# A change to a kernel

A Trainium2 kernel in Tile. Each change is traced through the code before it is run; then its result is given, and at the end why.

## The inputs

From the reference program:

~~~python
D_MODEL = 1024
BATCH = 1
SEQ = 256
DEPTH = 2
N_MIXERS = 2
N_NSA_LAYERS = (DEPTH + 1) // 2
N_DIFF_LAYERS = DEPTH // 2
HEAD_DIM = 64
ROPE_DIM = HEAD_DIM // 4
ROPE_THETA = 500000.0
NSA_HEADS = D_MODEL // HEAD_DIM
NSA_GROUPS = 4
NSA_HPG = NSA_HEADS // NSA_GROUPS
CMP_BLOCK = 32
CMP_STRIDE = 16
CMP_HIDDEN = 2 * HEAD_DIM
SEL_BLOCK = 64
SEL_TOPK = 16
WINDOW = 512
NSA_Q_CHUNK = 64
NSA_Q_W = NSA_HEADS * HEAD_DIM
NSA_KV_W = NSA_GROUPS * HEAD_DIM
NSA_IN = NSA_Q_W + 6 * NSA_KV_W + 3 * NSA_HEADS
DIFF_HEADS = D_MODEL // (2 * HEAD_DIM)
DIFF_V_DIM = 2 * HEAD_DIM
DIFF_W = DIFF_HEADS * 2 * HEAD_DIM
DIFF_IN = 3 * DIFF_W
ATT_BLOCK = 128
D_FF = 4 * D_MODEL
EPS = 1e-6
NEG_INF = -1e30
SEL_FORCE = 1e6
kernel_name = "hybrid_nsa_diffattn_adaln_trunk"
~~~

The reference program's inputs, by name, type and shape:

~~~text
x: float32 [1, 256, 1024]
c: float32 [1, 1024]
positions: int32 [1, 256]
ln_mix_g: float32 [2, 1024]
ln_mlp_g: float32 [2, 1024]
w_ada: float32 [2, 1024, 6144]
b_ada: float32 [2, 6144]
w_mlp_in: float32 [2, 1024, 4096]
w_mlp_out: float32 [2, 4096, 1024]
nsa_w_in: float32 [1, 1024, 2608]
nsa_b_gate: float32 [1, 48]
nsa_q_gain: float32 [1, 64]
nsa_k_gain: float32 [1, 3, 64]
nsa_pe_k: float32 [1, 32, 64]
nsa_w_ck1: float32 [1, 2048, 128]
nsa_w_ck2: float32 [1, 128, 64]
nsa_pe_v: float32 [1, 32, 64]
nsa_w_cv1: float32 [1, 2048, 128]
nsa_w_cv2: float32 [1, 128, 64]
nsa_w_out: float32 [1, 1024, 1024]
diff_w_in: float32 [1, 1024, 3072]
diff_q_gain: float32 [1, 64]
diff_k_gain: float32 [1, 64]
diff_lq1: float32 [1, 64]
diff_lk1: float32 [1, 64]
diff_lq2: float32 [1, 64]
diff_lk2: float32 [1, 64]
diff_subln_g: float32 [1, 128]
diff_w_out: float32 [1, 1024, 1024]
~~~

## The kernel

This version passes the check below.

~~~python
import math
from contextlib import ExitStack
import concourse.bass as bass
import concourse.tile as tile
from concourse import mybir
from concourse._compat import with_exitstack
F32 = mybir.dt.float32
F32R = mybir.dt.float32r
I32 = mybir.dt.int32
AF = mybir.ActivationFunctionType
ALU = mybir.AluOpType
AX = mybir.AxisListType
PSUM = bass.MemoryType.PSUM
P = 128
D = 1024
KT = D // P
S = 256
DFF = 4096
EPS = 1e-6
NEG = -1e30
LAM_INIT = 0.8 - 0.6 * math.exp(-0.3 * 1)
RND = 12582912.0
INV2PI = 0.15915494309189535
PI2 = (6.28125, 0.0019350051879882812, 3.0199157663446334e-07)
HALF_PI = 1.5707963267948966
@with_exitstack
def body(ctx: ExitStack, tc: tile.TileContext, a):
    nc = tc.nc
    vec, act, pool, pe = nc.vector, nc.scalar, nc.gpsimd, nc.tensor
    cp = ctx.enter_context(tc.tile_pool(name="cp", bufs=1))
    wp = ctx.enter_context(tc.tile_pool(name="wp", bufs=1))
    tp = ctx.enter_context(tc.tile_pool(name="tp", bufs=1))
    ap_ = ctx.enter_context(tc.tile_pool(name="ap", bufs=1))
    sp = ctx.enter_context(tc.tile_pool(name="sp", bufs=1))
    pp = ctx.enter_context(tc.tile_pool(name="pp", bufs=1, space=PSUM))
    def bank(tag="tr"):
        return pp.tile([P, 512], F32, name=tag, tag=tag, bufs={"acc": 4, "sc": 2, "tr": 2}[tag])
    def tmp():
        return tp.tile([P, 1024], F32, name="t", tag="t", bufs=4)
    def q4():
        return ap_.tile([P, 4, S], F32, name="q4", tag="q4", bufs=3)
    def z4():
        return ap_.tile([P, 4, S], F32R, name="z4", tag="z4", bufs=4)
    def small(shape, name, bufs=3, dt=F32):
        return sp.tile(shape, dt, name=name, tag=name, bufs=bufs)
    def split(h, l, src):
        act.copy(h, src)
        vec.tensor_tensor(l, src, h.bitcast(F32), op=ALU.subtract)
    def mm3(out, x, w, start, stop):
        pe.matmul(out, x[0], w[0], start=start, stop=False, skip_group_check=True)
        pe.matmul(out, x[0], w[1], start=False, stop=False, skip_group_check=True)
        pe.matmul(out, x[1], w[0], start=False, stop=stop, skip_group_check=True)
    RAW, LOOK = 4, 3
    items, units = [], []
    pos = {"dma": 0, "unit": 0, "use": 0}
    deferred = []
    def k4(r):
        return r.rearrange("p (k n) -> p k n", k=4)
    def plan(srcs, n):
        it = {"src": srcs, "n": n}
        items.append(it)
        ids = []
        for c in range(0, n, 1024):
            ids.append(len(units))
            units.append((len(items) - 1, "w", c, min(n, c + 1024)))
        return ids
    def plan_ada(l, c0, w, fin):
        kk = 2048 // w
        st = {"w": w}
        for k in range(0, KT, kk):
            src = a["w_ada"][l, k * P : (k + kk) * P, c0 : c0 + w].rearrange("(k p) n -> p k n", p=P)
            items.append({"src": [(lambda r, kk=kk: r.rearrange("p (k n) -> p k n", k=kk), src)], "n": 2048})
            for j in range(kk):
                units.append((len(items) - 1, "a", st, k + j, j * w, fin if k + j == KT - 1 else None))
    def plan_ada_pe(srcs, fin):
        for kh in range(2):
            items.append({"src": srcs(kh), "n": 2048})
        units.append((len(items) - 2, "p", fin))
    def plan_first(j):
        def srcs(kh):
            return [((lambda r, e=e: k4(r)[:, :, 256 * e : 256 * e + 256]),
                     a["w_ada"][0, 512 * kh : 512 * kh + 512, c0 : c0 + 256].rearrange("(k p) n -> p k n", p=P))
                    for e, c0 in enumerate((256 * j, D + 256 * j))]
        def fin(acc):
            cs = ada_cols(acc, 4)
            set_shift(0, 0, 2 * j, cs[:, 0:2])
            set_scale(0, 0, 2 * j, cs[:, 2:4])
        plan_ada_pe(srcs, fin)
    done = {}
    def issue(n):
        while pos["dma"] < min(len(items), n):
            it = items[pos["dma"]]
            pos["dma"] += 1
            it["raw"] = wp.tile([P, 2048], F32, name="wr", tag="wr", bufs=RAW)
            for f, src in it["src"]:
                nc.sync.dma_start(f(it["raw"]), src)
    def do_unit():
        u = pos["unit"]
        pos["unit"] += 1
        i = units[u][0]
        issue(i + RAW)
        r = items[i]["raw"]
        if units[u][1] == "w":
            _, _, c, e = units[u]
            h = wp.tile([P, 1024], F32R, name="wh", tag="wh", bufs=LOOK + 1)[:, 0 : e - c]
            l = wp.tile([P, 1024], F32R, name="wl", tag="wl", bufs=LOOK + 1)[:, 0 : e - c]
            split(h, l, r[:, c:e])
            done[u] = (h, l)
        elif units[u][1] == "p":
            fin = units[u][2]
            ps = bank()
            for k in (4, 5, 6, 7, 0, 1, 2, 3):
                c = k % 4
                pe.matmul(ps[32 * c : 32 * c + 32, :], condz[:, k], k4(items[i + k // 4]["raw"])[:, c], start=k >= 4,
                          stop=k < 4, skip_group_check=True, tile_position=(0, 32 * c))
            acc = tp.tile([P, 1024], F32, name="acc", tag="acc", bufs=2)[:, 0:512]
            act.copy(acc, ps)
            fin(acc)
        else:
            _, _, st, k, c, fin = units[u]
            w = st["w"]
            if k == 0:
                st["acc"] = tp.tile([P, 1024], F32, name="acc", tag="acc", bufs=2)[:, 0:w]
                vec.tensor_scalar(st["acc"], r[:, c : c + w], cond[:, 0:1], None, op0=ALU.mult)
            else:
                vec.scalar_tensor_tensor(st["acc"], r[:, c : c + w], cond[:, k : k + 1], st["acc"], op0=ALU.mult,
                                         op1=ALU.add)
            if fin is not None:
                fin(st["acc"])
    def run_deferred(force=False):
        while deferred and (force or deferred[0][0] <= pos["use"]):
            deferred.pop(0)[1]()
    def use(u):
        pos["use"] += 1
        ahead = 0
        for v in range(u, len(units)):
            if units[v][1] == "w":
                ahead += 1
                if ahead > LOOK - 1:
                    break
            while pos["unit"] <= v:
                do_unit()
        run_deferred()
        h, l = done.pop(u)
        return lambda c, w: (h[:, c : c + w], l[:, c : c + w])
    def weave(side, fill):
        for n in side:
            for _ in range(n or 0):
                next(fill, None)
        for _ in fill:
            pass
    def chain(*gens):
        for g in gens:
            yield from g
    ident = cp.tile([P, P], F32, name="ident")
    consts = cp.tile([P, 384 + 8 + 34], F32, name="consts")
    stage = [small([P, 512], "qn", 2) for _ in range(2)]
    c_rows = stage[0][0:8, 0:P]
    posi = stage[0][0:2, P : 2 * P].bitcast(I32)
    posf = stage[0][0:2, 2 * P : 3 * P]
    brows = stage[1][:, 0:P]
    NR = 44
    rows = stage[1][0:NR, P : 2 * P]
    nc.scalar.dma_start(c_rows, a["c"].rearrange("o (k p) -> (o k) p", p=P))
    nc.sync.dma_start(ident, a["consts"][:, 0:128])
    xt = cp.tile([P, 2, D], F32, name="xt")
    xv = a["x"].rearrange("o (t p) d -> p (o t) d", p=P)
    for t in range(2):
        nc.sync.dma_start(xt[:, t], xv[:, t])
    for r0, n, src in ((0, 96, a["b_ada"].rearrange("l (j p) -> (l j) p", p=P)),
                       (96, 16, a["ln_mix_g"].rearrange("l (k p) -> (l k) p", p=P)),
                       (112, 16, a["ln_mlp_g"].rearrange("l (k p) -> (l k) p", p=P))):
        nc.sync.dma_start(brows[r0 : r0 + n, :], src)
    nc.scalar.dma_start(posi, a["positions"].rearrange("o (t p) -> (o t) p", p=P))
    nc.scalar.dma_start(consts, a["consts"][:, 128:])
    cmask = consts[:, 0:256]
    bdones = consts[:, 256:384]
    invf = consts[:, 384:392]
    mcmp = consts[:, 392:424].rearrange("p (t c) -> p t c", t=2)
    rowm = consts[:, 424:426]
    onesP = cp.tile([P, P], F32, name="onesP")
    vec.memset(onesP, 1.0)
    kz = ap_.tile([P, 8, 2, S], F32, name="kz", tag="kz")
    vt = ap_.tile([P, 2, D], F32, name="vt", tag="vt")
    def rsqrt_mean(ss, w, shape, name):
        m, r, t = (small(shape, name + c) for c in "mrt")
        vec.tensor_scalar(m, ss, 1.0 / w, EPS, op0=ALU.mult, op1=ALU.add)
        act.activation(t, m, AF.Ln)
        act.activation(r, t, AF.Exp, scale=-0.5)
        vec.tensor_tensor(t, r, r, op=ALU.mult)
        vec.tensor_tensor(t, t, m, op=ALU.mult)
        vec.tensor_scalar(t, t, -0.5, 1.5, op0=ALU.mult, op1=ALU.add)
        vec.tensor_tensor(r, r, t, op=ALU.mult)
        return r
    vec.tensor_copy(posf, posi)
    cps = bank()
    pe.transpose(cps[:, 0:2], posf, ident[0:2, 0:2])
    pe.transpose(cps[:, 2:10], c_rows, ident[0:8, 0:8])
    pcol = small([P, 2], "pcol", 1)
    vec.tensor_copy(pcol, cps[:, 0:2])
    ccol = small([P, 8], "ccol", 1)
    vec.tensor_copy(ccol, cps[:, 2:10])
    ang = small([P, 2, 8], "ang", 1)
    for t in range(2):
        vec.tensor_scalar(ang[:, t], invf, pcol[:, t : t + 1], None, op0=ALU.mult)
    kk = small([P, 2, 8], "kk", 1)
    vec.tensor_scalar(kk, ang, INV2PI, RND, op0=ALU.mult, op1=ALU.add)
    vec.tensor_scalar(kk, kk, RND, None, op0=ALU.subtract)
    for c in PI2:
        vec.scalar_tensor_tensor(ang, kk, -c, ang, op0=ALU.mult, op1=ALU.add)
    aab = small([P, 2, 8], "aab", 1)
    vec.tensor_scalar(aab, ang, -1.0, None, op0=ALU.mult)
    vec.tensor_tensor(aab, aab, ang, op=ALU.max)
    vec.tensor_scalar(aab, aab, -1.0, HALF_PI, op0=ALU.mult, op1=ALU.add)
    trig = small([P, 2, 2, 8], "trig", 1)
    act.activation(trig[:, 0], aab, AF.Sin)
    sin_i = act.activation(trig[:, 1], ang, AF.Sin)
    ctx.enter_context(tc.issue_after(sin_i.ins))
    ld_i = act.preload_act_table_set("natural_log_exp_and_others")
    ctx.enter_context(tc.issue_after(ld_i.ins))
    cex = small([P, 8], "cex", 1)
    act.activation(cex, ccol, AF.Exp, scale=-1.0)
    vec.tensor_scalar(cex, cex, 1.0, None, op0=ALU.add)
    vec.reciprocal(cex, cex)
    cond = cp.tile([P, 8], F32, name="cond")
    vec.tensor_tensor(cond, ccol, cex, op=ALU.mult)
    condz = cp.tile([P, 8, 32], F32, name="condz")
    vec.memset(condz, 0.0)
    vec.tensor_copy(condz[:, :, 0], cond)
    modA, modB = {}, {}
    for l in range(2):
        for m in range(2):
            modA[l, m] = cp.tile([P, 8], F32, name=f"mA{l}{m}")
            modB[l, m] = cp.tile([P, 8], F32, name=f"mB{l}{m}")
    gates_row = {}
    def ada_cols(acc, n):
        bk = bank().rearrange("p (b c) -> p b c", c=64)
        for b in range(n):
            pe.matmul(bk[:, b], acc[:, b * P : (b + 1) * P], onesP[:, 0:64], start=True, stop=True)
        return bk[:, 0:n, 0]
    def set_shift(l, m, k0, cs):
        n = cs.shape[1]
        b0 = 48 * l + 24 * m + k0
        vec.tensor_tensor(modB[l, m][:, k0 : k0 + n], cs, bcol[:, b0 : b0 + n], op=ALU.add)
    def set_scale(l, m, k0, cs):
        n = cs.shape[1]
        b0 = 48 * l + 24 * m + 8 + k0
        c0 = 96 + 16 * m + 8 * l + k0
        A = modA[l, m][:, k0 : k0 + n]
        vec.tensor_tensor(A, cs, bcol[:, b0 : b0 + n], op=ALU.add)
        vec.scalar_tensor_tensor(A, A, 1.0, bcol[:, c0 : c0 + n], op0=ALU.add, op1=ALU.mult)
    def fin_shift(l, m):
        return lambda acc: set_shift(l, m, 0, ada_cols(acc, 8))
    def fin_scale(l, m):
        return lambda acc: set_scale(l, m, 0, ada_cols(acc, 8))
    def gate_bias(l, m):
        g = cp.tile([P, D], F32, name="g", tag="g", bufs=1)
        c0 = (2 + 3 * m) * D
        nc.gpsimd.dma_start(g, a["b_ada"][l : l + 1, c0 : c0 + D].to_broadcast([P, D]))
        return g
    def gate_half(g, n, acc):
        bk = bank()
        pe.matmul(bk, onesP, acc, start=True, stop=True)
        ns = slice(n * 512, (n + 1) * 512)
        vec.tensor_tensor(g[:, ns], bk, g[:, ns], op=ALU.add)
    def fin_gate(l, m):
        def f(acc):
            g = gate_bias(l, m)
            for n in range(2):
                gate_half(g, n, acc[:, n * 512 : (n + 1) * 512])
            gates_row[l, m] = g
        return f
    def plan_part_pe(l, m, j):
        g = {}
        def srcs(n):
            c0 = (3 * m + j) * D + 512 * n
            return lambda kh: [(k4, a["w_ada"][l, 512 * kh : 512 * kh + 512, c0 : c0 + 512]
                                .rearrange("(k p) n -> p k n", p=P))]
        def fin(n):
            def f(acc):
                if j < 2:
                    (set_shift, set_scale)[j](l, m, 4 * n, ada_cols(acc, 4))
                    return
                if n == 0:
                    g[0] = gate_bias(l, m)
                gate_half(g[0], n, acc)
                gates_row[l, m] = g[0]
            return f
        for n in range(2):
            plan_ada_pe(srcs(n), fin(n))
    def plan_part(l, m, j):
        fin = (fin_shift(l, m), fin_scale(l, m), fin_gate(l, m))[j]
        plan_ada(l, (3 * m + j) * D, 1024, fin)
    w_in = a["nsa_w_in"].rearrange("o (k p) n -> p (o k) n", p=P)
    w_dif = a["diff_w_in"].rearrange("o (k p) n -> p (o k) n", p=P)
    w_no = a["nsa_w_out"].rearrange("o (f h i d) n -> (o f) h d i n", f=2, h=2, i=4)
    w_do = a["diff_w_out"].rearrange("o (f i p) n -> p (o f) i n", f=2, i=4)
    def plan_rows(src3, c0):
        return [u for kh in range(2) for u in plan([(k4, src3[:, 4 * kh : 4 * kh + 4, c0 : c0 + 512])], 2048)]
    def plan_nsa_out(f, n):
        return plan([((lambda r, h=h: k4(r[64 * h : 64 * h + 64])), w_no[f, h, :, :, n * 512 : (n + 1) * 512])
                     for h in range(2)], 2048)
    def plan_diff_out(f, n):
        return plan([(k4, w_do[:, f, :, n * 512 : (n + 1) * 512])], 2048)
    U = {}
    for j in range(4):
        plan_first(j)
        for k in (2 * j, 2 * j + 1):
            U["kv", k] = plan([(lambda r: r[:, 0:1584], w_in[:, k, 1024:2608])], 1584)
    U["q", 0] = plan_rows(w_in, 0)
    U["q", 1] = plan_rows(w_in, 512)
    plan_part_pe(0, 0, 2)
    U["o", 0] = plan_nsa_out(0, 0) + plan_nsa_out(0, 1)
    plan_part_pe(0, 1, 0)
    plan_part_pe(0, 1, 1)
    U["o", 1] = plan_nsa_out(1, 0) + plan_nsa_out(1, 1)
    def plan_mlp(l, extra):
        w1 = a["w_mlp_in"][l].rearrange("(k p) n -> p k n", p=P)
        w2 = a["w_mlp_out"][l].rearrange("(f p) n -> p f n", p=P)
        NB = DFF // 512
        def up(b):
            for f2 in range(2):
                c0 = b * 512 + f2 * 256
                U["up", l, b, f2] = plan([(lambda r: r.rearrange("p (k n) -> p k n", k=8), w1[:, :, c0 : c0 + 256])],
                                         2048)
        def down(b):
            for n in range(2):
                U["dn", l, b, n] = plan([(k4, w2[:, 4 * b : 4 * b + 4, n * 512 : (n + 1) * 512])], 2048)
        up(0)
        for b in range(1, NB):
            up(b)
            if extra:
                plan_part(*extra.pop(0))
            down(b - 1)
        down(NB - 1)
    plan_mlp(0, [(0, 1, 2), (1, 0, 0), (1, 0, 1), (1, 1, 0)])
    for j, nm in enumerate(("k", "q", "v", "k", "q", "v")):
        U["d" + nm, j // 3] = plan_rows(w_dif, {"q": 0, "k": 1024, "v": 2048}[nm] + 512 * (j // 3))
    U["do", 0] = plan_diff_out(0, 0) + plan_diff_out(0, 1)
    plan_part(1, 0, 2)
    plan_part(1, 1, 1)
    U["do", 1] = plan_diff_out(1, 0) + plan_diff_out(1, 1)
    plan_mlp(1, [(1, 1, 2)])
    def norm_rows(t):
        xh = tmp()
        ss = small([P, 1], "lnss")
        act.activation(xh, xt[:, t], AF.Square, accum_out=ss)
        r = rsqrt_mean(ss, D, [P, 1], "ln")
        act.mul(xh, xt[:, t], r)
        return xh
    bcol = cp.tile([P, P], F32, name="bcol")
    cps = bank()
    pe.transpose(cps[:, 0:P], brows, ident)
    vec.tensor_copy(bcol, cps[:, 0:P])
    hh = ap_.tile([P, KT, S], F32R, name="hh", tag="hh")
    hl = ap_.tile([P, KT, S], F32R, name="hl", tag="hl")
    hf4 = [tmp().rearrange("p (k s) -> p k s", k=4) for _ in range(2)]
    for t in range(2):
        xh = norm_rows(t)
        for q in range(2):
            bk = bank()
            for j in range(4):
                k = 4 * q + j
                pe.transpose(bk[:, j * P : (j + 1) * P], xh[:, k * P : (k + 1) * P], ident)
            act.copy(hf4[q][:, :, t * P : (t + 1) * P], bk.rearrange("p (j s) -> p j s", j=4))
    issue(RAW)
    vec.memset(rows, 0.0)
    for r0, n, src in (
        (0, 16, a["nsa_pe_k"].rearrange("o (m r) d -> (o m) (r d)", r=2)),
        (16, 16, a["nsa_pe_v"].rearrange("o (m r) d -> (o m) (r d)", r=2)),
        (32, 1, a["diff_subln_g"]),
    ):
        nc.gpsimd.dma_start(rows[r0 : r0 + n, :], src)
    for r0, n, src in ((33, 1, a["nsa_q_gain"]), (34, 3, a["nsa_k_gain"].rearrange("o j d -> (o j) d")),
                       (37, 1, a["diff_q_gain"]), (38, 1, a["diff_k_gain"])):
        nc.gpsimd.dma_start(rows[r0 : r0 + n, :].rearrange("p (h d) -> p h d", h=2),
                            src[:, None, :].to_broadcast([n, 2, 64]))
    nc.gpsimd.dma_start(rows[39:40, 0:48], a["nsa_b_gate"])
    for j, n in enumerate(("diff_lq1", "diff_lq2", "diff_lk1", "diff_lk2")):
        nc.gpsimd.dma_start(rows[40 + j : 41 + j, 0:64], a[n])
    b_kc, b_vc, b_ks = bank("acc"), bank("acc"), bank("acc")
    b_m = [bank("acc"), bank("sc")]
    b_v = [bank("sc"), bank("tr")]
    for k in range(KT):
        if k % 2 == 0:
            while pos["unit"] < U["kv", k][0]:
                do_unit()
            run_deferred(True)
        hk = hf4[k // 4][:, k % 4]
        act.activation(hk, hk, AF.Identity, scale=modA[0, 0][:, k : k + 1], bias=modB[0, 0][:, k : k + 1])
        split(hh[:, k], hl[:, k], hk)
        while pos["unit"] <= U["kv", k][1]:
            do_unit()
        wu = [done.pop(u) for u in U["kv", k]]
        def w_(c, n):
            return tuple(z[:, c % 1024 : c % 1024 + n] for z in wu[c // 1024])
        st, sp_ = k == 0, k == KT - 1
        x_ = hh[:, k], hl[:, k]
        for bk, c0 in ((b_kc, 0), (b_vc, 256)):
            for m in range(2):
                mm3(bk[:, m * S : (m + 1) * S], w_(c0 + m * P, P), x_, st and m == 0, sp_)
        for t in range(2):
            ts = slice(t * P, (t + 1) * P)
            x_ = hh[:, k, ts], hl[:, k, ts]
            mm3(b_ks[:, t * 256 : t * 256 + 256], x_, w_(512, 256), st and t == 0, sp_)
            mm3(b_m[t][:, 0:256], x_, w_(768, 256), st, sp_)
            mm3(b_m[t][:, 256:512], x_, w_(1024, 256), False, sp_)
            mm3(b_v[t][:, 0:304], x_, w_(1280, 304), st, sp_)
    cols = cp.tile([P, NR], F32, name="cols")
    cps = bank()
    pe.transpose(cps[:, 0:NR], rows, ident[0:NR, 0:NR])
    vec.tensor_copy(cols, cps[:, 0:NR])
    gps = bank()
    for j, r in enumerate((33, 35, 36, 37, 38, 39)):
        n = 48 if r == 39 else 16
        pe.matmul(gps[:, 16 * j : 16 * j + n], ident[0:NR, r : r + 1].to_broadcast([NR, P]), rows[:, 0:n],
                  start=True, stop=True)
    gbg = cp.tile([P, 128], F32, name="gbg")
    vec.tensor_copy(gbg, gps[:, 0:128])
    gr = gbg[:, 0:80].rearrange("p (j d) -> p j d", j=5)
    bg = gbg[:, 80:128]
    pe2 = (cols[:, 0:16], cols[:, 16:32])
    gq_full, gk0 = cols[:, 33:34], cols[:, 34:35]
    subg = small([P, 1], "subg", 1)
    vec.tensor_scalar(subg, cols[:, 32:33], 1.0 - LAM_INIT, None, op0=ALU.mult)
    grot = cp.tile([P, 5], F32, name="grot")
    for j, cidx in enumerate((33, 35, 36, 37, 38)):
        vec.tensor_copy(grot[:, j : j + 1], cols[:, cidx : cidx + 1])
    vec.memset(grot[0:16, :], 1.0)
    vec.memset(grot[64:80, :], 1.0)
    csg = cp.tile([P, 5, 2, 2, 2, 8], F32, name="csg")
    for j in range(5):
        for cs in range(2):
            for t in range(2):
                vec.tensor_tensor(csg[:, j, cs, t], trig[:, cs, t][:, None, :].to_broadcast([P, 2, 8]),
                                  gr[:, j].rearrange("p (r f) -> p r f", r=2), op=ALU.mult)
    lp = small([64, 2], "lp", 1)
    vec.tensor_tensor(lp, cols[0:64, 40:42], cols[0:64, 42:44], op=ALU.mult)
    lps = bank()
    pe.matmul(lps[:, 0:2], onesP[0:64, :], lp, start=True, stop=True)
    le = small([P, 2], "le", 1)
    act.activation(le, lps[:, 0:2], AF.Exp)
    nlam = cp.tile([P, 1], F32, name="nlam")
    vec.tensor_tensor(nlam, le[:, 0:1], le[:, 1:2], op=ALU.subtract)
    vec.tensor_scalar(nlam, nlam, LAM_INIT, -1.0, op0=ALU.add, op1=ALU.mult)
    def rope(q, j, t, nh):
        q2 = q[:, :, 0:16].rearrange("p h (r f) -> p h r f", r=2)
        A = small([P, 8, 2, 8], "ropeA", 1)[:, 0:nh]
        B = small([P, 8, 2, 8], "ropeB", 1)[:, 0:nh]
        for o, cs in ((A, 0), (B, 1)):
            vec.tensor_tensor(o, q2, csg[:, j, cs, t][:, None, :, :].to_broadcast([P, nh, 2, 8]), op=ALU.mult)
        vec.tensor_tensor(q[:, :, 0:8], A[:, :, 0], B[:, :, 1], op=ALU.subtract)
        vec.tensor_tensor(q[:, :, 8:16], A[:, :, 1], B[:, :, 0], op=ALU.add)
    def head_norms(blocks, j, nh, finish, perm=False, plain=None, fill=1):
        n = nh * 64
        rs, qs = [], []
        for b in blocks:
            sq = tmp()[:, 0:n]
            act.activation(sq, b, AF.Square)
            ss = small([P, 8], "hns")[:, 0:nh]
            vec.reduce_sum(ss, sq.rearrange("p (h d) -> p h d", d=64), axis=AX.X)
            rs.append(rsqrt_mean(ss, 64, [P, nh], f"hn{nh}"))
        yield fill
        for b, r in zip(blocks, rs):
            q = small([P, 512], "qn", 2)[:, 0:n]
            qh, src = (z.rearrange("p (h d) -> p h d", d=64) for z in (q, b))
            if perm:
                for h in range(2):
                    vec.tensor_tensor(qh.rearrange("p (i h) d -> p h i d", h=2)[:, h], src[:, 4 * h : 4 * h + 4],
                                      r[:, 4 * h : 4 * h + 4, None].to_broadcast([P, 4, 64]), op=ALU.mult)
            else:
                vec.tensor_tensor(qh, src, r[:, :, None].to_broadcast([P, nh, 64]), op=ALU.mult)
            qs.append(q)
        yield fill
        if plain is not None:
            for t, q in enumerate(qs):
                bk = bank()
                for i in range(n // P):
                    pe.transpose(bk[:, i * P : (i + 1) * P], q[:, i * P : (i + 1) * P], ident)
                plain(t, bk)
        for t, q in enumerate(qs):
            rope(q.rearrange("p (h d) -> p h d", d=64), j, t, nh)
        yield fill
        for t, q in enumerate(qs):
            bk = bank()
            for i in range(n // P):
                pe.transpose(bk[:, i * P : (i + 1) * P], q[:, i * P : (i + 1) * P], ident)
            finish(t, bk)
    def to_kz(j, h0, nh):
        def f(t, bk):
            for ab in range(2):
                ps_ = slice(64 * ab, 64 * ab + 64)
                vec.tensor_scalar(kz[ps_, h0 : h0 + nh, ab, t * P : (t + 1) * P],
                                  bk[ps_, 0 : nh * P].rearrange("p (g s) -> p g s", g=nh), grot[ps_, j : j + 1], None,
                                  op0=ALU.mult)
        return f
    def to_q4(dst, gain):
        def f(t, bk):
            act.activation(dst[:, :, t * P : (t + 1) * P], bk.rearrange("p (i s) -> p i s", i=4), AF.Copy, scale=gain)
        return f
    def proj_rows(us):
        bks = [bank("acc") for _ in range(2)]
        def steps():
            for e, u in enumerate(us):
                w = use(u)
                for k2 in range(2):
                    k = 2 * e + k2
                    for t in range(2):
                        ts = slice(t * P, (t + 1) * P)
                        mm3(bks[t], (hh[:, k, ts], hl[:, k, ts]), w(k2 * 512, 512), k == 0, k == KT - 1)
                yield
        return bks, steps()
    vcp = vt[:, :, 512:1024].rearrange("p t (g i d) -> p t g i d", g=2, i=4)
    gates = cp.tile([P, 2, 16, 3], F32, name="gates")
    gcmp = cp.tile([P, 2, 16], F32, name="gcmp")
    kcbd = cp.tile([P, 2, 2, 16], F32, name="kcbd")
    pool.memset(kz, 0.0)
    pool.memset(kcbd, 0.0)
    kc2 = []
    for bk in (b_kc, b_vc):
        c2 = tmp()[:, 0:512].rearrange("p (g j) -> p g j", g=4)
        for gp in range(2):
            for h in range(2):
                for par in range(2):
                    src = bk[64 * h : 64 * h + 64, gp * S : gp * S + S].rearrange("p (j r) -> p r j", r=2)[:, par]
                    (act.copy if par else vec.tensor_copy)(c2[64 * par : 64 * par + 64, 2 * gp + h], src)
        kc2.append(c2)
    for br in range(2):
        for t in range(2):
            vps = b_m[t][:, 0:256] if br == 0 else b_v[t][:, 0:256]
            act.copy(vt[:, t, 256 * br : 256 * br + 256], vps)
    def kv_post():
        yield from head_norms([b_ks[:, 0:256], b_ks[:, 256:512]], 1, 4, to_kz(1, 0, 2))
        yield from head_norms([b_m[0][:, 256:512], b_m[1][:, 256:512]], 2, 4, to_kz(2, 2, 2))
        for t in range(2):
            gz = small([P, 48], "gz", 2)
            vec.tensor_tensor(gz, b_v[t][:, 256:304], bg, op=ALU.add)
            act.activation(gz, gz, AF.Exp, scale=-1.0)
            vec.tensor_scalar(gz, gz, 1.0, None, op0=ALU.add)
            vec.reciprocal(gates[:, t].rearrange("p h j -> p (h j)"), gz)
            vec.tensor_scalar(gcmp[:, t], gates[:, t, :, 0], rowm[:, t : t + 1], None, op0=ALU.mult)
        yield 0
    def compress():
        hid, w2 = [], []
        hbs = []
        for kv, w1n, w2n in ((0, "nsa_w_ck1", "nsa_w_ck2"), (1, "nsa_w_cv1", "nsa_w_cv2")):
            z = tmp()[:, 0:960].rearrange("p (m g c) -> p m g c", m=16, g=4)
            for mh in range(2):
                for g in range(4):
                    vec.tensor_tensor(z[:, 8 * mh : 8 * mh + 8, g],
                                      kc2[kv][:, g, 8 * mh : 8 * mh + 120].rearrange("p (c m) -> p m c", m=8),
                                      pe2[kv][:, 8 * mh : 8 * mh + 8][:, :, None].to_broadcast([P, 8, 15]), op=ALU.add)
            hb = bank()
            for m in range(16):
                pe.matmul(hb[:, 0:60], w1c[2 * kv + m // 8][:, m % 8], z[:, m].rearrange("p g c -> p (g c)"), start=m == 0, stop=m == 15)
            hbs.append(hb)
            yield 0
        for kv in range(2):
            hb = hbs[kv]
            he = small([P, 60], "he", 2)
            act.activation(he, hb[:, 0:60], AF.Exp, scale=-1.0)
            vec.tensor_scalar(he, he, 1.0, None, op0=ALU.add)
            vec.reciprocal(he, he)
            hd = small([P, 4, 15], "hid", 2)
            vec.tensor_tensor(hd.rearrange("p g c -> p (g c)"), hb[:, 0:60], he, op=ALU.mult)
            hid.append(hd)
        yield 1
        kb = bank()
        for h in range(2):
            pe.matmul(kb[64 * h : 64 * h + 64, 0:30], w2c[0], hid[0].rearrange("p (gp h) c -> p h gp c", h=2)[:, h],
                      start=True, stop=True)
        sq = small([P, 30], "csq", 1)
        act.activation(sq, kb[:, 0:30], AF.Square)
        hp = [tmp() for _ in range(2)]
        for gp in range(2):
            pool.memset(hp[gp], 0.0)
            for g2 in range(2):
                for i in range(4):
                    o0 = (4 * g2 + i) * P + 32 * i + 16 * g2
                    vec.tensor_copy(hp[gp][:, o0 : o0 + 15], hid[1][:, 2 * gp + g2])
        yield 1
        sb = bank()
        pe.matmul(sb[:, 0:30], bdones, sq, start=True, stop=True)
        rr = rsqrt_mean(sb[:, 0:30], 64, [P, 30], "cr")
        for h in range(2):
            ps_ = slice(64 * h, 64 * h + 64)
            vec.scalar_tensor_tensor(kcbd[ps_, :, h, 0:15], kb[ps_, 0:30].rearrange("p (g c) -> p g c", g=2),
                                     gk0[ps_], rr[ps_].rearrange("p (g c) -> p g c", g=2), op0=ALU.mult, op1=ALU.mult)
        yield 0
        for gp in range(2):
            vb = bank()
            for e in range(8):
                pe.matmul(vb[:, 64 * e : 64 * e + 64], hp[gp][:, e * P : (e + 1) * P], w2c[1], start=True, stop=True)
            act.copy(vt[:, gp, 512:1024], vb)
        yield 0
    w1c, w2c = [], []
    for w1n, w2n in (("nsa_w_ck1", "nsa_w_ck2"), ("nsa_w_cv1", "nsa_w_cv2")):
        w1v = a[w1n].rearrange("o (e m p) n -> p (o e) m n", p=P, e=2)
        for e in range(2):
            w1 = ap_.tile([P, 8, P], F32, name="w1c", tag="z4", bufs=4)
            nc.sync.dma_start(w1, w1v[:, e])
            w1c.append(w1)
        w2 = small([P, 64], "w2c", 2)
        nc.sync.dma_start(w2, a[w2n].rearrange("o p n -> (o p) n"))
        w2c.append(w2)
    def cmp_branch(hf, qC):
        bk = bank()
        for t in range(2):
            for i in range(4):
                c0 = t * P + 32 * i
                pe.matmul(bk[:, c0 : c0 + 32], qC[:, i, t * P : (t + 1) * P],
                          kcbd[:, hf].rearrange("p h c -> p (h c)"), start=True, stop=True)
        sc = tmp()[:, 0:256].rearrange("p (t e c) -> p t e c", t=2, e=8)
        bv = bk[:, 0:256].rearrange("p (t e c) -> p t e c", t=2, e=8)
        mx = small([P, 2, 8], "cmx", 2)
        for t in range(2):
            vec.tensor_tensor(sc[:, t], bv[:, t], mcmp[:, t][:, None, :].to_broadcast([P, 8, 16]), op=ALU.add)
        vec.reduce_max(mx, sc, axis=AX.X)
        vec.tensor_tensor(sc, sc, mx[:, :, :, None].to_broadcast([P, 2, 8, 16]), op=ALU.subtract)
        act.activation(sc, sc, AF.Exp, scale=0.125)
        sm = small([P, 2, 8], "csm", 2)
        vec.reduce_sum(sm, sc, axis=AX.X)
        vec.reciprocal(sm, sm)
        gv = gcmp[:, :, 8 * hf : 8 * hf + 8].rearrange("p t (h i) -> p t i h", h=2)
        smv = sm.rearrange("p t (i h) -> p t i h", h=2)
        for t in range(2):
            vec.tensor_tensor(smv[:, t], smv[:, t], gv[:, t], op=ALU.mult)
        vec.tensor_tensor(sc, sc, sm[:, :, :, None].to_broadcast([P, 2, 8, 16]), op=ALU.mult)
        yield 1 - hf
        bk = bank()
        for t in range(2):
            pe.transpose(bk[:, t * P : (t + 1) * P], sc[:, t].rearrange("p e c -> p (e c)"), ident)
        pc = small([P, S], "pcT", 2)
        act.copy(pc, bk[:, 0:256])
        pcs[hf] = pc
    pcs = {}
    T2 = ((0, slice(0, 128)), (1, slice(128, 384)))
    class Pair:
        def __init__(s, hf, i, qT):
            s.hf, s.i, s.qT = hf, i, qT
            s.mx, s.nb, s.sm = (small([P, 2, 2, 2], n) for n in ("mx", "nb", "sm"))
            s.pr = ap_.tile([P, 2, 2, 384], F32, name="pr", tag="pr", bufs=2)
            s.pts = {}
        def scores(s, br):
            kb = kz[:, 2 * br + s.hf]
            p0, p1 = bank("sc"), bank("sc")
            pe.matmul(p0[:, 0:256], s.qT[:, s.i, 0:P], kb[:, :, 0:P], start=True, stop=True)
            pe.matmul(p1, s.qT[:, s.i, P:S], kb, start=True, stop=True)
            for t, (ps, w, m) in enumerate(((p0, P, cmask[:, 128:256]), (p1, 256, cmask))):
                for h in range(2):
                    vec.tensor_tensor_reduce(s.pr[:, br, h, T2[t][1]], ps[:, h * w : (h + 1) * w], m, 1.0, -3e38,
                                             ALU.add, ALU.max, s.mx[:, br, h, t : t + 1])
            vec.tensor_scalar(s.nb[:, br], s.mx[:, br], -0.125, None, op0=ALU.mult)
        def exps(s, br):
            for h in range(2):
                for t, sl in T2:
                    act.activation(s.pr[:, br, h, sl], s.pr[:, br, h, sl], AF.Exp, scale=0.125,
                                   bias=s.nb[:, br, h, t : t + 1], accum_out=s.sm[:, br, h, t : t + 1])
        def norms(s, br):
            vec.reciprocal(s.sm[:, br], s.sm[:, br])
            a0 = 8 * s.hf + s.i
            vec.tensor_tensor(s.sm[:, br], s.sm[:, br],
                              gates[:, :, a0 : a0 + 5 : 4, 1 + br].rearrange("p t h -> p h t"), op=ALU.mult)
        def scale(s, br, h):
            for t, sl in T2:
                vec.tensor_scalar(s.pr[:, br, h, sl], s.pr[:, br, h, sl], s.sm[:, br, h, t : t + 1], None, op0=ALU.mult)
        def trans(s, br, h):
            tb = bank()
            for e in range(3):
                pe.transpose(tb[:, e * P : (e + 1) * P], s.pr[:, br, h, e * P : (e + 1) * P], ident)
            pt = small([P, 384], "pT", 4)
            act.copy(pt, tb[:, 0:384])
            s.pts[br, h] = pt
        def values(s, oh, ol):
            ob = bank()
            g0 = 2 * s.hf
            for br in range(2):
                for h in range(2):
                    vs = slice(256 * br + 64 * (g0 + h), 256 * br + 64 * (g0 + h) + 64)
                    pe.matmul(ob[64 * h : 64 * h + 64, 0:256], vt[:, 0, vs], s.pts[br, h][:, 0:256], start=br == 0,
                              stop=False, skip_group_check=True)
                for h in range(2):
                    vs = slice(256 * br + 64 * (g0 + h), 256 * br + 64 * (g0 + h) + 64)
                    pe.matmul(ob[64 * h : 64 * h + 64, P:S], vt[:, 1, vs], s.pts[br, h][:, 256:384], start=False,
                              stop=False, skip_group_check=True)
            for h in range(2):
                pe.matmul(ob[64 * h : 64 * h + 64, 0:256], vcp[:, s.hf, h, s.i], pcs[s.hf], start=False, stop=True,
                          skip_group_check=True)
            split(oh[:, s.i], ol[:, s.i], ob[:, 0:256])
    def pairs(hf, qT, prev=None):
        for i in range(4):
            cur = Pair(hf, i, qT)
            cur.scores(0)
            yield 0
            if prev is not None:
                for h in range(2):
                    prev.scale(0, h)
                    prev.trans(0, h)
            cur.scores(1)
            cur.exps(0)
            yield 1 if hf == 0 or i > 0 else 0
            if prev is not None:
                for h in range(2):
                    prev.scale(1, h)
                    prev.trans(1, h)
                yield 0
                prev.values(*o4[prev.hf])
            cur.exps(1)
            cur.norms(0)
            cur.norms(1)
            prev = cur
        left.append(prev)
    def drain(prev):
        yield 1
        for br in range(2):
            for h in range(2):
                prev.scale(br, h)
                prev.trans(br, h)
        yield 1
        prev.values(*o4[prev.hf])
    left = []
    def out_proj(o, us0, us1, g, l, m):
        bks = [[bank("acc") for _ in range(2)] for _ in range(2)]
        def one(f, n, e, w, t):
            for i in (2 * e, 2 * e + 1):
                ts = slice(t * P, (t + 1) * P)
                mm3(bks[t][n], (o[f][0][:, i, ts], o[f][1][:, i, ts]), w((i - 2 * e) * 512, 512), f == 0 and i == 0,
                    f == 1 and i == 3)
        def first():
            for n in range(2):
                for e in range(2):
                    w = use(us0[2 * n + e])
                    for t in range(2):
                        one(0, n, e, w, t)
                    yield
        def second():
            for n in range(2):
                ws = [use(us1[2 * n + e]) for e in range(2)]
                for t in range(2):
                    for e in range(2):
                        one(1, n, e, ws[e], t)
                    yield t, n
        return bks, first(), second()
    def residual(t, n, bk, g):
        ns = slice(n * 512, (n + 1) * 512)
        y = tmp()[:, 0:512]
        vec.tensor_tensor(y, bk, g[:, ns], op=ALU.mult)
        vec.tensor_tensor(xt[:, t, ns], xt[:, t, ns], y, op=ALU.add)
    def prenorm(l, m, t):
        xh = norm_rows(t)
        ts = slice(t * P, (t + 1) * P)
        for q in range(2):
            bk = bank()
            for j in range(4):
                k = 4 * q + j
                pe.transpose(bk[:, j * P : (j + 1) * P], xh[:, k * P : (k + 1) * P], ident)
            h4 = tmp()[:, 0:512].rearrange("p (j s) -> p j s", j=4)
            for j in range(4):
                k = 4 * q + j
                vec.tensor_scalar(h4[:, j], bk[:, j * P : (j + 1) * P], modA[l, m][:, k : k + 1],
                                  modB[l, m][:, k : k + 1], op0=ALU.mult, op1=ALU.add)
            qs = slice(4 * q, 4 * q + 4)
            split(hh[:, qs, ts], hl[:, qs, ts], h4)
    def mlp(l):
        NB = DFF // 512
        hid = {}
        acc = [[None] * 2 for _ in range(2)]
        def up(b):
            zh, zl = z4(), z4()
            for f2 in range(2):
                bk = bank("sc")
                for e, u in enumerate(U["up", l, b, f2]):
                    w = use(u)
                    for k4_ in range(4):
                        k = 4 * e + k4_
                        for f in range(2):
                            mm3(bk[:, f * S : (f + 1) * S], w(k4_ * 256 + f * P, P), (hh[:, k], hl[:, k]),
                                k == 0 and f == 0, k == KT - 1)
                r = tmp()[:, 0:512]
                act.activation(r, bk, AF.Relu)
                s2 = tmp()[:, 0:512]
                act.activation(s2, r, AF.Square)
                fs = slice(2 * f2, 2 * f2 + 2)
                split(zh[:, fs].rearrange("p f s -> p (f s)"), zl[:, fs].rearrange("p f s -> p (f s)"), s2)
            hid[b] = (zh, zl)
        def down(b):
            zh, zl = hid.pop(b)
            for n in range(2):
                for e, u in enumerate(U["dn", l, b, n]):
                    w = use(u)
                    for t in range(2):
                        ts = slice(t * P, (t + 1) * P)
                        if acc[n][t] is None:
                            acc[n][t] = bank("acc")
                        for f in (2 * e, 2 * e + 1):
                            mm3(acc[n][t], (zh[:, f, ts], zl[:, f, ts]), w((f - 2 * e) * 512, 512),
                                b == 0 and f == 0, b == NB - 1 and f == 3)
        up(0)
        for b in range(1, NB):
            up(b)
            down(b - 1)
        down(NB - 1)
        return acc
    bq0, g0 = proj_rows(U["q", 0])
    weave(chain(kv_post(), compress()), g0)
    o4 = [(z4(), z4()) for _ in range(2)]
    bq1, g1 = proj_rows(U["q", 1])
    qT0, qC0 = q4(), q4()
    weave(chain(head_norms(bq0, 0, 8, to_q4(qT0, grot[:, 0:1]), True, to_q4(qC0, gq_full)), cmp_branch(0, qC0),
                pairs(0, qT0)), g1)
    qT1, qC1 = q4(), q4()
    bks, first, second = out_proj(o4, U["o", 0], U["o", 1], None, 0, 1)
    weave(chain(head_norms(bq1, 0, 8, to_q4(qT1, grot[:, 0:1]), True, to_q4(qC1, gq_full), 0), cmp_branch(1, qC1),
                pairs(1, qT1, left.pop()), (x for _ in range(1) for x in drain(left.pop()))), first)
    for t, n in second:
        run_deferred(True)
        residual(t, n, bks[t][n], gates_row[0, 0])
        if n == 1:
            prenorm(0, 1, t)
    acc = mlp(0)
    run_deferred(True)
    for t in range(2):
        for n in range(2):
            residual(t, n, acc[n][t], gates_row[0, 1])
        prenorm(1, 0, t)
    pool.memset(kz, 0.0)
    o4 = [(z4(), z4()) for _ in range(2)]
    class Head:
        def __init__(s, h, qT):
            s.h, s.i, s.qT = h, h % 4, qT
            s.mx, s.nb, s.sm = (small([P, 2, 2], n) for n in ("dmx", "dnb", "dsm"))
            s.pr = ap_.tile([P, 2, 2, 384], F32, name="pr", tag="pr", bufs=2)[:, 0]
        def scores(s):
            p0, p1 = bank("sc"), bank("sc")
            pe.matmul(p0[:, 0:256], s.qT[:, s.i, 0:P], kz[:, s.h, :, 0:P], start=True, stop=True)
            pe.matmul(p1, s.qT[:, s.i, P:S], kz[:, s.h], start=True, stop=True)
            for t, (ps, w, m) in enumerate(((p0, P, cmask[:, 128:256]), (p1, 256, cmask))):
                for c in range(2):
                    vec.tensor_tensor_reduce(s.pr[:, c, T2[t][1]], ps[:, c * w : (c + 1) * w], m, 1.0, -3e38,
                                             ALU.add, ALU.max, s.mx[:, t, c : c + 1])
            vec.tensor_scalar(s.nb, s.mx, -0.125, None, op0=ALU.mult)
        def exps(s):
            for c in range(2):
                for t, sl in T2:
                    act.activation(s.pr[:, c, sl], s.pr[:, c, sl], AF.Exp, scale=0.125, bias=s.nb[:, t, c : c + 1],
                                   accum_out=s.sm[:, t, c : c + 1])
        def combine(s):
            vec.reciprocal(s.sm, s.sm)
            vec.tensor_scalar(s.sm[:, :, 1], s.sm[:, :, 1], nlam, None, op0=ALU.mult)
            for t, sl in T2:
                vec.tensor_scalar(s.pr[:, 0, sl], s.pr[:, 0, sl], s.sm[:, t, 0:1], None, op0=ALU.mult)
                vec.scalar_tensor_tensor(s.pr[:, 0, sl], s.pr[:, 1, sl], s.sm[:, t, 1:2], s.pr[:, 0, sl],
                                         op0=ALU.mult, op1=ALU.add)
        def trans(s):
            tb = bank()
            for e in range(3):
                pe.transpose(tb[:, e * P : (e + 1) * P], s.pr[:, 0, e * P : (e + 1) * P], ident)
            s.pt = small([P, 384], "pT", 4)
            act.copy(s.pt, tb[:, 0:384])
        def values(s):
            ob = bank()
            hs = slice(s.h * P, (s.h + 1) * P)
            pe.matmul(ob[:, 0:P], s.pt[:, 0:P], vt[:, 0, hs], start=True, stop=True)
            pe.matmul(ob[:, P:S], s.pt[:, P : 2 * P], vt[:, 0, hs], start=True, stop=False)
            pe.matmul(ob[:, P:S], s.pt[:, 2 * P : 3 * P], vt[:, 1, hs], start=False, stop=True)
            sq = tmp()[:, 0:P]
            ss = small([P, 2], "dss")
            for t in range(2):
                act.activation(sq, ob[:, t * P : (t + 1) * P], AF.Square, accum_out=ss[:, t : t + 1])
            r = rsqrt_mean(ss, 128, [P, 2], "dn")
            s.on = small([P, 512], "qn", 2)[:, 0:256].rearrange("p (t d) -> p t d", t=2)
            for t in range(2):
                vec.tensor_scalar(s.on[:, t], ob[:, t * P : (t + 1) * P], r[:, t : t + 1], None, op0=ALU.mult)
        def finish(s):
            bk = bank()
            for t in range(2):
                pe.transpose(bk[:, t * P : (t + 1) * P], s.on[:, t], ident)
            oh, ol = (z[:, s.i] for z in o4[s.h // 4])
            act.activation(oh, bk[:, 0:256], AF.Copy, scale=subg)
            vec.scalar_tensor_tensor(ol, bk[:, 0:256], subg, oh.bitcast(F32), op0=ALU.mult, op1=ALU.subtract)
    def heads(hs, qT, fill):
        live = []
        for h in list(hs) + [None] * 3:
            live.insert(0, Head(h, qT) if h is not None else None)
            del live[4:]
            c = live + [None] * (4 - len(live))
            if c[0]:
                c[0].scores()
            if c[1]:
                c[1].combine()
                c[1].trans()
            if c[0]:
                c[0].exps()
            yield fill
            if c[3]:
                c[3].finish()
            if c[2]:
                c[2].values()
    def v_evac(j, bks):
        for t in range(2):
            act.copy(vt[:, t, 512 * j : 512 * j + 512], bks[t])
        yield 0
    bk0, gk = proj_rows(U["dk", 0])
    weave(iter(()), gk)
    bq0, gq = proj_rows(U["dq", 0])
    weave(head_norms(bk0, 4, 8, to_kz(4, 0, 4)), gq)
    bv0, gv = proj_rows(U["dv", 0])
    qT0 = q4()
    weave(head_norms(bq0, 3, 8, to_q4(qT0, grot[:, 3:4])), gv)
    bk1, gk = proj_rows(U["dk", 1])
    weave(v_evac(0, bv0), gk)
    bq1, gq = proj_rows(U["dq", 1])
    bq1s = bq1
    weave(chain(head_norms(bk1, 4, 8, to_kz(4, 4, 4)), heads(range(0, 2), qT0, 1)), gq)
    bv1, gv = proj_rows(U["dv", 1])
    qT1 = q4()
    weave(chain(head_norms(bq1, 3, 8, to_q4(qT1, grot[:, 3:4])), heads(range(2, 4), qT0, 1)), gv)
    bks, first, second = out_proj(o4, U["do", 0], U["do", 1], None, 1, 1)
    weave(chain(v_evac(1, bv1), heads(range(4, 8), qT1, 1)), first)
    for t, n in second:
        run_deferred(True)
        residual(t, n, bks[t][n], gates_row[1, 0])
        if n == 1:
            prenorm(1, 1, t)
    acc = mlp(1)
    run_deferred(True)
    ov = a["out"].rearrange("o (t p) d -> p (o t) d", p=P)
    for n in range(2):
        for t in range(2):
            residual(t, n, acc[n][t], gates_row[1, 1])
            ns = slice(n * 512, (n + 1) * 512)
            nc.sync.dma_start(ov[:, t, ns], xt[:, t, ns])
def shape_constants():
    import numpy as np
    c = np.zeros((P, 512 + 8 + 34), np.float32)
    c[:, 0:128] = np.eye(P)
    p = np.arange(P)
    c[:, 256:384] = np.where(p[None, :] <= p[:, None], 0.0, NEG)
    c[:, 384:512] = (p[None, :] // 64) == (p[:, None] // 64)
    c[:, 512:520] = np.float32(500000.0) ** (-np.arange(0, 16, 2, dtype=np.float32) / np.float32(16))
    for t in range(2):
        tok = t * P + p
        for j in range(16):
            ok = (16 * j + 31 <= tok) & (j < 15)
            c[:, 520 + 16 * t + j] = np.where(ok, 0.0, NEG)
        c[:, 552 + t] = tok >= 31
    return c
_INS = ['x', 'c', 'positions', 'ln_mix_g', 'ln_mlp_g', 'w_ada', 'b_ada', 'w_mlp_in', 'w_mlp_out', 'nsa_w_in',
        'nsa_b_gate', 'nsa_q_gain', 'nsa_k_gain', 'nsa_pe_k', 'nsa_w_ck1', 'nsa_w_ck2', 'nsa_pe_v', 'nsa_w_cv1',
        'nsa_w_cv2', 'nsa_w_out', 'diff_w_in', 'diff_q_gain', 'diff_k_gain', 'diff_lq1', 'diff_lk1', 'diff_lq2',
        'diff_lk2', 'diff_subln_g', 'diff_w_out']
def kernel(**inputs):
    import numpy as np
    import concourse.bacc as bacc
    from concourse.bass_utils import run_bass_kernel_spmd
    nc = bacc.Bacc("TRN2", target_bir_lowering=False, num_devices=1)
    arrays, args = {}, {}
    def add(name, arr):
        arrays[f"in_{name}_dram"] = arr
        args[name] = nc.dram_tensor(f"in_{name}_dram", arr.shape, mybir.dt.from_np(arr.dtype),
                                    kind="ExternalInput").ap()
    for name in _INS:
        add(name, np.ascontiguousarray(inputs[name]))
    add("consts", shape_constants())
    args["out"] = nc.dram_tensor("out_0_dram", (1, S, D), F32, kind="ExternalOutput").ap()
    with tile.TileContext(nc) as tc:
        body(tc, args)
    r = run_bass_kernel_spmd(nc, [arrays], core_ids=[0])
    return r.results[0]["out_0_dram"]
~~~

## The check

Each version is built for the chip and then run in the instruction-level simulator with its race detector on. The run must end, and the outputs must be finite and agree with the reference within bounds. A version can fail by a data race, a semaphore race, a deadlock, NaN or inf, wrong values, a read of memory that it has not written, or a refusal by the build. The simulator fills memory that was never written with NaN and refuses most reads of bytes that still belong to an earlier tile. Tile gives a tile its slot at its first write; tiles of one tag take their slots in the order in which the code first writes them, while other ready work may be reordered; a deadlock over slots is found when the kernel is built. The race detector takes semaphore waits and drains, with what follows from them, as order. Queue order serves between TensorE's matmuls and transposes, except in the row-tile case below; on another engine it does not order a compute instruction's write after an earlier compute instruction's read, whatever the distance. It also counts as data races, when nothing orders them, two engines on one PSUM bank and 32-partition quadrant, reads included; two matmuls from different row tiles of one tiling mode into one bank and quadrant; and two Pool instructions in which different Q7 cores both read or both write the same 16 partitions, the cores being counted from each operand's start partition. A wait on an engine's compute instruction covers its earlier compute instructions. Most reads of SBUF or PSUM bytes last written under another tensor's name are refused, padding included.

## Change 1, to the kernel above

~~~diff
--- before.py
+++ after.py
@@ -180,7 +180,7 @@
     rowm = consts[:, 424:426]
     onesP = cp.tile([P, P], F32, name="onesP")
     vec.memset(onesP, 1.0)
-    kz = ap_.tile([P, 8, 2, S], F32, name="kz", tag="kz")
+    kz = ap_.tile([P, 8, S], F32, name="kz", tag="kz")
     vt = ap_.tile([P, 2, D], F32, name="vt", tag="vt")
     def rsqrt_mean(ss, w, shape, name):
         m, r, t = (small(shape, name + c) for c in "mrt")
@@ -488,11 +488,8 @@
             finish(t, bk)
     def to_kz(j, h0, nh):
         def f(t, bk):
-            for ab in range(2):
-                ps_ = slice(64 * ab, 64 * ab + 64)
-                vec.tensor_scalar(kz[ps_, h0 : h0 + nh, ab, t * P : (t + 1) * P],
-                                  bk[ps_, 0 : nh * P].rearrange("p (g s) -> p g s", g=nh), grot[ps_, j : j + 1], None,
-                                  op0=ALU.mult)
+            vec.tensor_scalar(kz[:, h0 : h0 + nh, t * P : (t + 1) * P], bk[:, 0 : nh * P].rearrange("p (g s) -> p g s", g=nh),
+                              grot[:, j : j + 1], None, op0=ALU.mult)
         return f
     def to_q4(dst, gain):
         def f(t, bk):
@@ -514,7 +511,6 @@
     gates = cp.tile([P, 2, 16, 3], F32, name="gates")
     gcmp = cp.tile([P, 2, 16], F32, name="gcmp")
     kcbd = cp.tile([P, 2, 2, 16], F32, name="kcbd")
-    pool.memset(kz, 0.0)
     pool.memset(kcbd, 0.0)
     kc2 = []
     for bk in (b_kc, b_vc):
@@ -635,6 +631,13 @@
         pcs[hf] = pc
     pcs = {}
     T2 = ((0, slice(0, 128)), (1, slice(128, 384)))
+    def score_banks(q, k):
+        bks = bank("sc"), bank("sc")
+        for bk, ts, w in zip(bks, (slice(0, P), slice(P, S)), (P, S)):
+            for h in range(2):
+                ps_ = slice(64 * h, 64 * h + 64)
+                pe.matmul(bk[:, h * w : (h + 1) * w], q[ps_, ts], k[ps_, 0:w], start=True, stop=True)
+        return bks
     class Pair:
         def __init__(s, hf, i, qT):
             s.hf, s.i, s.qT = hf, i, qT
@@ -642,10 +645,7 @@
             s.pr = ap_.tile([P, 2, 2, 384], F32, name="pr", tag="pr", bufs=2)
             s.pts = {}
         def scores(s, br):
-            kb = kz[:, 2 * br + s.hf]
-            p0, p1 = bank("sc"), bank("sc")
-            pe.matmul(p0[:, 0:256], s.qT[:, s.i, 0:P], kb[:, :, 0:P], start=True, stop=True)
-            pe.matmul(p1, s.qT[:, s.i, P:S], kb, start=True, stop=True)
+            p0, p1 = score_banks(s.qT[:, s.i], kz[:, 2 * br + s.hf])
             for t, (ps, w, m) in enumerate(((p0, P, cmask[:, 128:256]), (p1, 256, cmask))):
                 for h in range(2):
                     vec.tensor_tensor_reduce(s.pr[:, br, h, T2[t][1]], ps[:, h * w : (h + 1) * w], m, 1.0, -3e38,
@@ -823,7 +823,6 @@
         for n in range(2):
             residual(t, n, acc[n][t], gates_row[0, 1])
         prenorm(1, 0, t)
-    pool.memset(kz, 0.0)
     o4 = [(z4(), z4()) for _ in range(2)]
     class Head:
         def __init__(s, h, qT):
@@ -831,9 +830,7 @@
             s.mx, s.nb, s.sm = (small([P, 2, 2], n) for n in ("dmx", "dnb", "dsm"))
             s.pr = ap_.tile([P, 2, 2, 384], F32, name="pr", tag="pr", bufs=2)[:, 0]
         def scores(s):
-            p0, p1 = bank("sc"), bank("sc")
-            pe.matmul(p0[:, 0:256], s.qT[:, s.i, 0:P], kz[:, s.h, :, 0:P], start=True, stop=True)
-            pe.matmul(p1, s.qT[:, s.i, P:S], kz[:, s.h], start=True, stop=True)
+            p0, p1 = score_banks(s.qT[:, s.i], kz[:, s.h])
             for t, (ps, w, m) in enumerate(((p0, P, cmask[:, 128:256]), (p1, 256, cmask))):
                 for c in range(2):
                     vec.tensor_tensor_reduce(s.pr[:, c, T2[t][1]], ps[:, c * w : (c + 1) * w], m, 1.0, -3e38,
~~~

### Trace

1. The hunks, in order.
- `kz` goes from `[P, 8, 2, S]` to `[P, 8, S]` (pool `ap`, tag `kz`, one slot): 16 KiB to 8 KiB per partition.
- `to_kz`: the two 64-partition `tensor_scalar` writes become one 128-partition write into `kz[:, h0:h0+nh, t*P:(t+1)*P]` from a `tr` bank.
- The first `pool.memset(kz, 0.0)` is removed.
- New `score_banks(q, k)`: two `sc` banks, four matmuls, operands on partitions 0:64 and 64:128.
- `Pair.scores` calls it with `qT[:, i]` and `kz[:, 2*br+hf]`.
- The second `pool.memset(kz, 0.0)` is removed.
- `Head.scores` calls it with `qT[:, i]` and `kz[:, h]`.

2. Is every byte of `kz` written before it is read, now that the memsets are gone? Layer 0: `to_kz(1, 0, 2)` writes groups 0:2 and `to_kz(2, 2, 2)` writes groups 2:4. `head_norms` calls `finish(t, bk)` for t = 0 and 1, so columns 0:128 and 128:256 are both covered, on all 128 partitions. `Pair.scores` reads group `2*br + hf`: 0 and 2 for hf = 0, 1 and 3 for hf = 1. `weave(chain(kv_post(), compress()), g0)` runs to its end before the first `pairs`. Groups 4:8 are not read in layer 0.
Layer 1: `to_kz(4, 0, 4)` runs in the weave with `gq` before `heads(range(0, 2), ...)`. `to_kz(4, 4, 4)` stands first in the next chain, well ahead of `heads(range(4, 8), ...)`. All reads find bytes written under the name `kz`.

3. Is the new write legal, and does it read written PSUM? For `nh = 4` in `head_norms`, n = 256 and two transposes fill `bk[:, 0:256]`; `to_kz` has its own nh = 2 and reads `bk[:, 0:256]`. In layer 1, n = 512, four transposes, and `to_kz` with nh = 4 reads `bk[:, 0:512]`. The output is `[128, nh, 128]` fp32 in SBUF, one tensor input in PSUM, and the pointer scalar `grot[:, j:j+1]` is `[128, 1]`. Columns 1, 2 and 4 of `grot` are all written by the `tensor_copy` loop. Shapes agree.

4. What order leaves with the memsets? The first gave a write-after-write edge from GpSimd to the `to_kz` writes, which is no longer needed. The second stood between layer 0's score matmuls (reads of `kz`) and layer 1's writes. Now the `tensor_scalar` of `to_kz(4, 0, 4)` overwrites groups 0:4 directly after TensorE reads of the same tile, a write-after-read on `kz` from which Tile derives a cross-engine wait. The neighbour `pool.memset(kcbd, 0.0)` touches another tensor and stays.

5. Are the values the same? Before, `kz[p, g, ab, :]` held the keys for p in `64*ab : 64*ab+64` and zero elsewhere, so one K = 128 matmul gave, in output columns `ab*w : (ab+1)*w`, the sum over that half only. Now the matmuls run as follows.
- bank 0, w = 128, h = 0: `bk[:, 0:128] = q[0:64, 0:128].T @ k[0:64, 0:128]`
- bank 0, h = 1: `bk[:, 128:256] = q[64:128, 0:128].T @ k[64:128, 0:128]`
- bank 1, w = 256, h = 0: `bk[:, 0:256] = q[0:64, 128:256].T @ k[0:64, 0:256]`
- bank 1, h = 1: `bk[:, 256:512] = q[64:128, 128:256].T @ k[64:128, 0:256]`

The readers take `ps[:, h*w:(h+1)*w]`, the same columns. The arithmetic matches the old form.

6. Does the second `start=True` in a bank spoil the first result? The Trainium skill, page "PSUM — Partial Sum Buffer", states that such a matmul clears the written-bits of the bank, not the data. Each matmul here is a whole group (`start=True, stop=True`) and nothing accumulates afterwards, so the h = 0 columns keep their numbers. The widest output ends at column 512, inside one 2 KiB bank.

7. Are the operands legal? The Trainium skill, page "TensorE: Matmul & The Clock Gate", states that the row of the tile position follows the partition where both operands start in SBUF, at 0, 32, 64 or 96. For h = 1, `q[ps_, ts]` and `k[ps_, 0:w]` both start at partition 64; the output starts at PSUM partition 0 and has 128 partitions. Both operands are fp32, K = 64, M = 128, N at most 256. That is a permitted placement, so a refusal by the build is not expected.

8. Are the two matmuls into one bank ordered? From step 7, h = 0 uses array rows 0:64 and h = 1 uses rows 64:128: two row tiles of the same 64-row tiling. Both write `bk[:, ...]` on partitions 0:128, so all four quadrants of the same bank, and they are issued back to back by `for h in range(2)`.
- Data edge: their inputs are read-only and their outputs are disjoint columns (0:128 against 128:256, 0:256 against 256:512). Nothing one writes is read by the other.
- Waits: the h = 0 matmul waits for the `sc` slot and for its inputs, and h = 1 waits at most for its own inputs from ScalarE and VectorE. None of those producers depends on the h = 0 matmul. The first reader, `tensor_tensor_reduce`, comes after both in the code.
- Tile serializes same-bank pairs on two engines, while two TensorE instructions receive queue order only. The check does not accept queue order across row tiles.
- The Trainium skill, page "PSUM — Partial Sum Buffer", states that different row tiles must not access one bank at the same time, and that two such writes into one bank and quadrant raise the collision error.

`score_banks` places both halves in one tile from `bank("sc")`, with no drain or wait between them. The pair is unordered.

9. Where is it met first? The earlier matmul with a 64-partition operand, `pe.matmul(lps[:, 0:2], onesP[0:64, :], lp, ...)`, is alone in its bank. The writes to `kb[64*h : 64*h+64]` and `ob[64*h : 64*h+64]` are column tiles with K = 128 on different quadrants. The first row-tile pair is in `pairs(0, qT0)`: i = 0, `cur.scores(0)`, `kz[:, 0]`, first `sc` bank, columns 0:128 and 128:256. It repeats in the second bank, and in every call: 8 pairs × 2 branches plus 8 heads = 24 calls, 48 bank pairs.

10. Remaining places. `sc` slots: two per call with `bufs` 2, taken in the same order as `p0, p1` were, and bank 0 is first written before bank 1, so no new slot cycle arises. SBUF use falls by 8 KiB per partition. PSUM use is unchanged at 4 + 2 + 2 banks.

11. Weighing. Coverage of `kz`, shapes, values, space and slots all close. One fault stands: matmuls from row tiles 0 and 64 write the same bank and quadrants with only queue order between them, which holds on every schedule since no wait links them. The build is expected to accept the kernel, and the race detector is expected to report a PSUM bank conflict at the first `score_banks` call in layer 0.

Verdict before the run: it fails with a data race (chance of passing: 4 in 100).

### Result

The version failed with a data race.

~~~text
PsumBankConflict: PSUM bank conflict (core 0): PE WRITE(sc_1334) and the earlier PE WRITE(sc_1334) both use PSUM bank 6, partitions 0-31, and nothing orders them: the earlier instruction is PE instruction #561 and engine PE is only synchronized with PE instructions through #536. PSUM collision: two Tensor Engine matmuls from different row tiles (stationary operands at SBUF partitions 0 and 64, tiling mode 64x128) write the same PSUM bank quadrant (partitions 0-127 and 0-127) without ordering. The PE array runs different row tiles of one tiling mode concurrently; on trn2 this is NRT error 1004 (PSUM_COLLISION) at 4 or more fp32 columns per matmul and silently wrong sums at 1-2 columns.
Prior Instruction I-1336 :  PE Matmult out=[dt.float32@sc_1334_set:[[512, 128], [1, 128]]] in=[dt.float32@kz_89_set:[[2048, 64], [1, 128]], dt.float32@q4_1123_set:[[1024, 64], [1, 128]]] start_tensor_calc=True stop_tensor_calc=True tile_size=(64, 128) tile_position=(0, 0) 
Current Instruction I-1337 :  PE Matmult out=[dt.float32@sc_1334_set+128:[[512, 128], [1, 128]]] in=[dt.float32@kz_89_set+131072:[[2048, 64], [1, 128]], dt.float32@q4_1123_set+65536:[[1024, 64], [1, 128]]] start_tensor_calc=True stop_tensor_calc=True tile_size=(64, 128) tile_position=(64, 0)  update:S[PE_49]+=2
~~~

## Trying a fix

Step 8 of the trace found this fault. I-1336 and I-1337 are its h = 0 and h = 1 matmuls: tile positions (0, 0) and (64, 0), both in sc_1334, bank 6. PE is synchronized only through #536, short of #561. Each row tile needs its own bank, for both callers.

~~~diff
--- before.py
+++ after.py
@@ -634,8 +634,8 @@
     def score_banks(q, k):
         bks = bank("sc"), bank("sc")
-        for bk, ts, w in zip(bks, (slice(0, P), slice(P, S)), (P, S)):
-            for h in range(2):
-                ps_ = slice(64 * h, 64 * h + 64)
-                pe.matmul(bk[:, h * w : (h + 1) * w], q[ps_, ts], k[ps_, 0:w], start=True, stop=True)
+        for h, bk in enumerate(bks):
+            ps_ = slice(64 * h, 64 * h + 64)
+            for t, sl in T2:
+                pe.matmul(bk[:, sl], q[ps_, t * P : (t + 1) * P], k[ps_, 0 : (t + 1) * P], start=True, stop=True)
         return bks
     class Pair:
@@ -646,8 +646,8 @@
             s.pts = {}
         def scores(s, br):
-            p0, p1 = score_banks(s.qT[:, s.i], kz[:, 2 * br + s.hf])
-            for t, (ps, w, m) in enumerate(((p0, P, cmask[:, 128:256]), (p1, 256, cmask))):
+            bks = score_banks(s.qT[:, s.i], kz[:, 2 * br + s.hf])
+            for t, m in enumerate((cmask[:, 128:256], cmask)):
                 for h in range(2):
-                    vec.tensor_tensor_reduce(s.pr[:, br, h, T2[t][1]], ps[:, h * w : (h + 1) * w], m, 1.0, -3e38,
+                    vec.tensor_tensor_reduce(s.pr[:, br, h, T2[t][1]], bks[h][:, T2[t][1]], m, 1.0, -3e38,
                                              ALU.add, ALU.max, s.mx[:, br, h, t : t + 1])
             vec.tensor_scalar(s.nb[:, br], s.mx[:, br], -0.125, None, op0=ALU.mult)
@@ -831,8 +831,8 @@
             s.pr = ap_.tile([P, 2, 2, 384], F32, name="pr", tag="pr", bufs=2)[:, 0]
         def scores(s):
-            p0, p1 = score_banks(s.qT[:, s.i], kz[:, s.h])
-            for t, (ps, w, m) in enumerate(((p0, P, cmask[:, 128:256]), (p1, 256, cmask))):
+            bks = score_banks(s.qT[:, s.i], kz[:, s.h])
+            for t, m in enumerate((cmask[:, 128:256], cmask)):
                 for c in range(2):
-                    vec.tensor_tensor_reduce(s.pr[:, c, T2[t][1]], ps[:, c * w : (c + 1) * w], m, 1.0, -3e38,
+                    vec.tensor_tensor_reduce(s.pr[:, c, T2[t][1]], bks[c][:, T2[t][1]], m, 1.0, -3e38,
                                              ALU.add, ALU.max, s.mx[:, t, c : c + 1])
             vec.tensor_scalar(s.nb, s.mx, -0.125, None, op0=ALU.mult)
~~~

Each `sc` bank now receives matmuls from one row tile only, in columns 0:128 and 128:384, and queue order suffices there. A later call reuses a slot only after the VectorE readers, which waited for those matmuls. The count stays at two banks per call, and 384 columns fit one bank. Both readers take the same slices from `T2`. The main risk is a hidden fault behind the first stop; the chance of passing is high. Chance of passing: 93 in 100.

The patched version passed the check.

The run confirms that giving each row tile its own `sc` tile removes the conflict in both callers; the patched version was not run on a chip. It cures the fault with no wait put between the row tiles and keeps the smaller `kz` without memsets. It gives up an early release: with t outermost, `bks[0]` is last read by the third of four reductions, where `p0` was by the second. Looping over h first in both readers would mend that.

## Why change 1 failed

The rule of step 8 applies: different row tiles must not write one bank and quadrant at the same time, and disjoint columns do not help. The message gives error 1004 from 4 fp32 columns per matmul; these have 128 and 256, so a chip would likely report it (not run). The original kernel was protected by the zero-padded `kz`: one K = 128 matmul per bank.

The trace in hindsight. Step 8 decided it, and the run bears it out. The message's offsets agree with step 9: `kz` group 0, `qT[:, 0]` and columns 0:128 against 128:256, likely the layer 0 call. The count 16 + 8 = 24 calls, 48 bank pairs, holds. The runs settle step 7: the build accepted operands at partition 64. Step 4 rested on Tile deriving the write-after-read wait on `kz`. The patched version also lacks both memsets of `kz`, so steps 2 and 4 hold in the simulator. The trace named no second fault, and the passing run showed none.

To carry over. When a K = 128 matmul is split into matmuls whose operands start at partitions 0 and 64, check which PSUM bank and quadrants each one writes. Disjoint columns of one bank do not separate row tiles; where two of them of one tiling mode write the same bank and quadrant, give each its own bank or put a wait or an explicit drain between them.
